# A change to a kernel

A Trainium2 kernel in raw Bass. Each change is traced through the code before it is run; then its result is given, and at the end why.

## The inputs

From the reference program:

~~~python
D_MODEL = 1024
BATCH = 1
SEQ = 512
DEPTH = 2
N_MIXERS = 2
SB_HEADS = 16
SB_HEAD_DIM = D_MODEL // SB_HEADS
Q_BLOCK = 128
HG_EXPAND = 128
HG_HEADS = D_MODEL // HG_EXPAND
HG_KEY_DIM = HG_EXPAND
HG_VAL_DIM = D_MODEL // HG_HEADS
HG_CHUNK = 64
D_FF = 4 * D_MODEL
N_SB = (DEPTH + N_MIXERS - 1) // N_MIXERS
N_HG = DEPTH // N_MIXERS
EPS = 1e-6
CHUNK = 64
CONV_K = 4
GLA_HEADS = 4
GLA_DK = 64
GLA_DV = 128
GLA_QK = GLA_HEADS * GLA_DK
GLA_WIDTH = GLA_HEADS * GLA_DV
GLA_GATE_RANK = 16
GLA_GATE_TEMP = 16.0
DIFF_HEADS = 4
DIFF_DH = 64
DIFF_DV = 2 * DIFF_DH
DIFF_QK = DIFF_HEADS * 2 * DIFF_DH
DIFF_WIDTH = DIFF_HEADS * DIFF_DV
MIX_WIDTH = GLA_WIDTH + DIFF_WIDTH
GLA_CONV_WIDTH = 2 * GLA_QK + GLA_WIDTH
SPLIT_SIZES = (GLA_QK, GLA_QK, GLA_WIDTH, GLA_GATE_RANK, GLA_WIDTH,
               DIFF_QK, DIFF_QK, DIFF_WIDTH, DIFF_WIDTH)
IN_WIDTH = 2 * GLA_QK + 2 * GLA_WIDTH + GLA_GATE_RANK + 2 * DIFF_QK + 2 * DIFF_WIDTH
_drawn_inputs = setup_inputs
def setup_inputs(seed=0):
    out = dict(first_inputs(seed))
    for name, value in second_inputs(seed + 1).items():
        if name != "x":
            out[name + "_2"] = value
    return out
def setup_inputs(seed=0):
    import zlib
    import numpy as np
    out = dict(_drawn_inputs(seed))
    spreads = {}
    factors = {'norm_gains': 2.988,
     'sb_q_gain': 8.0,
     'sb_k_gain': 8.0,
     'hg_norm_gain': 8.0,
     'b_ada_2': 3.701,
     'norm_g_2': 8.0,
     'w_gk_2': 3.286,
     'b_gk_2': 8.0,
     'gla_norm_g_2': 8.0,
     'qn_g_2': 8.0,
     'kn_g_2': 8.0,
     'lam_q1_2': 8.0,
     'lam_k1_2': 8.0,
     'lam_q2_2': 6.952,
     'lam_k2_2': 8.0,
     'diff_norm_g_2': 8.0}
    for name, (base, spread) in spreads.items():
        noise = np.random.default_rng([zlib.crc32(name.encode()), seed]).standard_normal(out[name].shape)
        drawn = base * np.exp(spread * noise) if base else spread * noise
        out[name] = __import__('jax').numpy.asarray(drawn.astype(out[name].dtype))
    for name, factor in factors.items():
        out[name] = (out[name] * factor).astype(out[name].dtype)
    return out
~~~

## The kernel

This version passes the check below. Parts that the changes do not touch are left out, as marked.

~~~python
import math
from contextlib import ExitStack
import numpy as np
import concourse.bass as bass
from concourse import mybir
P = 128
SEQ = 512
D_MODEL = 1024
KT = D_MODEL // P
ST = SEQ // P
D_FF = 4 * D_MODEL
FH = D_FF // 2 // P
EPS = 1e-6
LAM_INIT = [0.8 - 0.6 * math.exp(-0.3 * l) for l in range(2)]
NEG = -1e30
DH = 64
PAIRS = D_MODEL // P
HG_HEADS = D_MODEL // P
CHUNK = 64
NCH = SEQ // CHUNK
DIFF_HEADS = 4
GLA_PAIRS = 2
# ... lines 23 to 31 left out
T_ATT = 0
T_ATT_O = T_ATT + 3 * PAIRS
# ... lines 34 to 43 left out
GLA_Q, GLA_K, GLA_V, GLA_R, GLA_Z, DIFF_Q, DIFF_K, DIFF_V, DIFF_Z = 0, 256, 512, 1024, 1040, 1552, 2064, 2576, 3088
B2_COLUMNS = [GLA_R]
for _p in range(GLA_PAIRS):
    B2_COLUMNS += [GLA_Q + P * _p, GLA_K + P * _p, GLA_V + 2 * P * _p, GLA_V + 2 * P * _p + P, GLA_Z + 2 * P * _p,
# ... lines 48 to 56 stand in the diff
    at, n = {}, 0
    for name, width in [("ng00", KT), ("ng01", KT), ("ng10", KT), ("ng11", KT), ("qg", 1), ("kg", 1), ("hgg", 1),
                        ("c", KT)]:
        at[name] = n
# ... lines 61 to 68 left out
class At:
    def __init__(self, rep, j=None, body=0):
        if isinstance(j, int):
            rep, j = rep + j * body, None
        self.rep, self.j, self.body = rep, j, body
    def __add__(self, k):
        return At(self.rep + k, self.j, self.body)
    def of(self, mul, add=0):
        v = self.rep * mul + add
        return v if self.j is None else self.j * (self.body * mul) + v
# ... lines 79 to 81 left out
    def map(self, mul, add=0):
        return At(self.rep * mul + add, self.j, self.body * mul)
def build_program(nc, stream, ada_w, x_in, vecs_in, mats_in, lvmask_in, wgk_in, y_out):
    with ExitStack() as ctx:
        def sb(name, shape, dt):
            return ctx.enter_context(nc.sbuf_tensor(name, shape, dt))
        def psum(name, shape):
            return ctx.enter_context(nc.psum_tensor(name, shape, F32))
        def sem(name):
            return ctx.enter_context(nc.semaphore(name))
        x = sb("x", [P, KT, SEQ], F32)
        h_hi = sb("h_hi", [P, KT, SEQ], F32R)
        h_lo = sb("h_lo", [P, KT, SEQ], F32R)
        raw = sb("raw", [P, RAW, KT, P], F32)
        w_hi = sb("w_hi", [P, 2, KT, P], F32R)
        w_lo = sb("w_lo", [P, 2, KT, P], F32R)
        a_hi0 = sb("a_hi0", [P, KT, SEQ], F32R)
# ... lines 99 to 105 stand in the diff
        sml = sb("sml", [P, 64], F32)
        acc = sb("acc", [P, SEQ], F32)
        wgk = sb("wgk", [GATE_RANK, 2, 2 * P], F32)
        scr = sb("scr", [P, 17, SEQ], F32)
        with nc.sbuf_tensor("a_hi1", [P, KT, SEQ], F32R) as a_hi1, nc.sbuf_tensor("a_lo1", [P, KT, SEQ], F32R) as a_lo1:
            pass
        scr2 = sb("scr2", [P, 16, SEQ], F32)
        def a_hi(k):
            return a_hi0[:, k] if k < KT else a_hi1[:, k - KT]
# ... lines 115 to 124 stand in the diff
        whi_ready = sem("whi_ready")
        wlo_ready = sem("wlo_ready")
        tile_used = sem("tile_used")
        x_ready = sem("x_ready")
# ... lines 129 to 138 left out
        matr_ready = sem("matr_ready")
# ... lines 140 to 142 left out
        def ev(name):
            if name not in s:
                s[name] = sem(name)
            return s[name]
        def vec(name, k=0):
            return vecs[:, VC[name] + k:VC[name] + k + 1]
# ... lines 149 to 158 left out
        def split_hi(act, t):
            act.wait_ge(raw_in[raw_slot(t)], raw_count(t))
            if t.rep >= 2:
                act.wait_ge(tile_used, t.of(1, -1))
            nc.scalar.activation(w_hi[:, t.rep % 2], raw[:, raw_slot(t)], ACT.Copy).then_inc(whi_ready, 1)
        def split_lo(pool, t):
            pool.wait_ge(whi_ready, t.of(1, 1))
            nc.gpsimd.tensor_tensor(w_lo[:, t.rep % 2], raw[:, raw_slot(t)], w_hi[:, t.rep % 2].bitcast(F32),
                                    ALU.subtract).then_inc(wlo_ready, 1)
        def gemm(pe, t, o, rhs, kts, first, last, waits=None, free=None):
            pe.wait_ge(wlo_ready, t.of(1, 1))
            if free:
                pe.wait_ge(*free)
            bank = ps_g[o % 2]
            for n, (k, kk) in enumerate(kts):
                if waits is not None:
                    waits(pe, k)
                hi, lo = rhs(k)
                for m, (w, r) in enumerate([(w_hi, hi), (w_hi, lo), (w_lo, hi)]):
                    ins = nc.tensor.matmul(bank[:], w[:, t.rep % 2, kk], r, start=(first and n == 0 and m == 0),
                                           stop=(last and n == len(kts) - 1 and m == 2))
            if kts[-1][1] == KT - 1:
                ins.then_inc(tile_used, 1)
        def h_rhs(k):
# ... lines 183 to 185 left out
        ALL = [(k, k) for k in range(KT)]
        H1, H2 = ALL[:KT // 2], ALL[KT // 2:]
        def absolute(dst, src):
            return nc.vector.tensor_scalar(dst.bitcast(I32), src.bitcast(I32), 0x7FFFFFFF, None, ALU.bitwise_and)
# ... lines 190 to 230 left out
        def lo_part(dve, n, k, shift):
            dve.wait_ge(hhi_ready, KT * n + k + 1)
            hi = h_hi[:, k].bitcast(F32)
            nc.vector.scalar_tensor_tensor(h_lo[:, k], tmp_x[k % 2], shift(k), hi, ALU.add,
                                           ALU.subtract).then_inc(h_ready, 1)
# ... lines 236 to 238 left out
        def resid_dve(dve, t, d, r, q, gate=None, squares=True, down=False, nxt=None):
            dve.wait_ge(tile_used, t.of(1, 1))
            xd, bank = x[:, d.v], ps_g[(d if down else t).rep % 2][:]
            if down:
                dve.wait_ge(x_ready, r.v)
                nc.vector.tensor_tensor(tmp_x[0], bank, rstd_x, ALU.mult).then_inc(scaled, 1)
                dve.wait_ge(scaled, r.of(1, 1 - (KT if r.rep < 3 * KT else 2 * KT)))
                nc.vector.tensor_tensor(xd, tmp_x[0], xd, ALU.add).then_inc(x_ready, 1)
            elif gate is None:
                nc.vector.tensor_tensor(xd, bank, xd, ALU.add).then_inc(x_ready, 1)
            else:
                nc.vector.scalar_tensor_tensor(xd, bank, gate(d), xd, ALU.mult, ALU.add).then_inc(x_ready, 1)
# ... lines 251 to 254 left out
        def sum_dve(dve, q):
            dve.wait_ge(xsq_ready, q.of(1, 1))
            dve.wait_ge(acc_ready, q.v)
            nc.vector.tensor_tensor(acc[:], acc[:], xsq[q.rep % 2], ALU.add).then_inc(acc_ready, 1)
# ... lines 259 to 265 left out
        def prologue_act(act):
            c3 = small[:, 16:24]
            act.wait_ge(matr_ready, 3)
            act.activation(c3, c3, ACT.Exp, scale=-1.0).then_inc(csil_act, 1)
            act.wait_ge(csil_act, 1)
            act.activation(c3, c3, ACT.Ln, bias=1.0).then_inc(csil_act, 1)
            act.wait_ge(csil_dve, 1)
            act.activation(c3, small[:, 24:32], ACT.Exp).then_inc(csil_act, 1)
        class Unit:
            def __init__(self, name, mat, width, sq, rstd):
                self.mat, self.width, self.sq, self.rstd = mat, width, sq, rstd
                self.sq_ready, self.stat_ready = sem(name + "_sq_ready"), sem(name + "_stat_ready")
                self.ln_done, self.rstd_ready = sem(name + "_ln_done"), sem(name + "_rstd_ready")
            def act_square(self, act, n, src):
                if n.rep:
                    act.wait_ge(self.stat_ready, n.v)
                act.activation(self.sq, src, ACT.Square).then_inc(self.sq_ready, 1)
            def pe_stat(self, pe, n):
                pe.wait_ge(self.sq_ready, n.of(1, 1))
                if n.rep:
                    pe.wait_ge(self.ln_done, n.v)
                nc.tensor.matmul(ps_s[:], mats[:, self.mat], self.sq, start=True,
                                 stop=True).then_inc(self.stat_ready, 1)
            def act_rstd(self, act, n, used, k):
                act.wait_ge(self.stat_ready, n.of(1, 1))
                if n.rep:
                    act.wait_ge(used, k)
                act.activation(self.rstd, ps_s[:], ACT.Ln, bias=small[:, 0:1],
                               scale=1.0 / self.width).then_inc(self.ln_done, 1)
# ... lines 295 to 314 stand in the diff
                self.abs_ready, self.exp_done = sem(name + "_abs_ready"), sem(name + "_exp_done")
                self.ln_ready, self.ready = sem(name + "_ln_ready"), sem(name + "_ready")
            def dve_abs(self, dve, n, src):
                if n.rep:
                    dve.wait_ge(self.ready, n.v)
                absolute(self.buf, src).then_inc(self.abs_ready, 1)
            def act(self, act, n):
                act.wait_ge(self.abs_ready, n.of(1, 1))
                act.activation(self.buf, self.buf, ACT.Exp, scale=-1.0).then_inc(self.exp_done, 1)
                act.wait_ge(self.exp_done, n.of(1, 1))
                act.activation(self.buf, self.buf, ACT.Ln, bias=1.0).then_inc(self.ln_ready, 1)
            def dve_min(self, dve, n, src, dst):
# ... lines 327 to 396 stand in the diff
            drain = a and not g
            def free(i):
# ... lines 399 to 456 stand in the diff
                    act.wait_ge(lam_dot, 1)
# ... lines 458 to 502 stand in the diff
            ins.then_inc(au_ready, 1)
        def att_qk_dve(dve, g, k, dst, gain):
            dve.wait_ge(att_unit.rstd_ready, g.of(2, k + 1))
# ... lines 506 to 540 stand in the diff
            with eng.Fori(0, (n - 4) // 2) as j:
                for k in range(2):
                    step(eng, At(k + 3, j, 2), At(k + 2, j, 2), At(k + 1, j, 2))
# ... lines 544 to 549 left out
        def out_begun_pe(pe, T, R, ready, kts):
            for d in range(2):
                gemm(pe, At(T + d), T + d, a_rhs, kts, False, True, ready)
            for d in range(2, KT):
                gemm(pe, At(T + d), T + d, a_rhs, ALL, True, True, None, (x_ready, R + d - 1))
# ... lines 555 to 561 left out
        def out_pool(pool, T, last=False):
# ... lines 563 to 632 left out
        def ffn_act(act, m, T, n, R, Q, nxt=None):
            for half in range(2):
                for quarter in (2 * half, 2 * half + 1):
                    dst = a_hi0 if quarter % 2 == 0 else a_hi1
# ... lines 637 to 677 left out
        def ffn_dve(dve, m, T, n, R, Q, nxt=None):
            dve.wait_ge(nrstd_ready, n + 1)
            clear_acc(dve, n)
            for half in range(2):
                for quarter in (2 * half, 2 * half + 1):
                    hi, lo = (a_hi0, a_lo0) if quarter % 2 == 0 else (a_hi1, a_lo1)
                    for j in quarter_loop(dve, m, quarter):
                        for k in range(4):
# ... lines 686 to 695 left out
                            nc.vector.tensor_tensor(lo[:, at], s_b[k % 2], hi[:, at].bitcast(F32),
                                                    ALU.subtract).then_inc(a_ready, 1)
# ... lines 698 to 702 left out
            nc.vector.tensor_tensor(mod[:, m], ps_t[:, 0:MOD_TILES], vecs[:, VC[f"b_ada{m}"]:VC[f"b_ada{m}"] + MOD_TILES],
                                    ALU.add).then_inc(mod_ready, 1)
            dve.wait_ge(mod_ready, 2 * m + 1)
            g = vecs[:, VC[f"norm_g{m}"]:VC[f"norm_g{m}"] + KT]
            nc.vector.scalar_tensor_tensor(mod[:, m, KT:2 * KT], mod[:, m, KT:2 * KT], 1.0, g, ALU.add,
                                           ALU.mult).then_inc(mod_ready, 1)
            dve.wait_ge(mod_ready, 2 * m + 2)
        kk, bb, hv, qq, sg = ([scr[:, 2 * i + k] for k in range(2)] for i in range(5))
        ls_b, lf_b, u1_b, hsq_b, hrstd_b, u0_b = (scr[:, 10 + i] for i in range(6))
        u_b, kf_b, ot_b = [u0_b, u1_b], u0_b, hsq_b
# ... lines 713 to 719 stand in the diff
        hd_ready, he_ready, hqk_ready, hlev_ready, hsel_done = (ev("hd_ready"), ev("he_ready"), ev("hqk_ready"),
                                                                ev("hlev_ready"), ev("hsel_done"))
        heb_ready, hqr_ready, hinter_ready, hsi_ready = ev("heb_ready"), ev("hqr_ready"), ev("hinter_ready"), ev("hsi_ready")
        hpv_ready, hot_ready, hog_ready, hohi_ready, holo_ready, hzero = (
            ev("hpv_ready"), ev("hot_ready"), ev("hog_ready"), ev("hohi_ready"), ev("holo_ready"), ev("hzero"))
        def blocks(ap, n):
            return ap.rearrange("p (b n) -> p b n", n=n)
        ORDER_HG = [NL - 1] + list(range(NL - 1))
        def hg_level_pe(pe, a, n):
            l = ORDER_HG[n]
            if n == 0:
                pe.wait_ge(hk_ready, a.of(1, 1))
                pe.wait_ge(hq_ready, a.of(1, 1))
# ... lines 733 to 742 left out
            for i in range(ST):
# ... lines 744 to 748 left out
                ins = nc.tensor.matmul(out, k[:, ts], rhs, start=True, stop=True)
            ins.then_inc(hlev_ready, 1)
        def hg_inter_pe(pe, a):
            def part(bank, col, k, j):
# ... lines 753 to 758 left out
            part(2, 3, kv_b[:, 0:P], 2).then_inc(hinter_ready, 1)
            pe.wait_ge(hsel_done, a.of(NL, 7))
            part(0, 0, kv_b[:, P:2 * P], 3)
            part(0, 1, kv_b[:, 2 * P:3 * P], 3).then_inc(hinter_ready, 1)
        INTER = {(0, 1): 0, (1, 2): 1, (2, 3): 2, (0, 2): 3, (1, 3): 4, (0, 3): 5}
        def hg_pv_pe(pe, a):
            pe.wait_ge(hsel_done, a.of(8, 8))
            pe.wait_ge(hsi_ready, a.of(2, 2))
            pe.wait_ge(h_turn.done, a.of(1, 1))
            pe.wait_ge(hot_ready, a.v)
            for i in range(ST):
                for j in range(i, ST):
                    s = sd_b[:, P * i:P * i + P] if i == j else si_b[:, P * INTER[i, j]:P * INTER[i, j] + P]
                    ins = nc.tensor.matmul(ps_o[:, P * j:P * j + P], hv[a.rep % 2][:, P * i:P * i + P], s,
# ... lines 773 to 775 left out
        def hg_pe(pe, g, a, b):
# ... lines 777 to 779 left out
            drain = a and not g
# ... lines 781 to 821 left out
        def hg_front_act(act, g, part):
# ... lines 823 to 830 left out
            else:
                n = g.map(3, part - 1)
                dst, done = (qq[par], hqe_ready) if part == 2 else (sg[par], hsg_ready)
# ... lines 834 to 869 left out
        def hg_front_dve(dve, g, part, stage=0):
# ... lines 871 to 1021 left out
        FIRST_TILE = {it: 1 + 6 * it[1] if it[0] == "gla" else 1 + 6 * GLA_PAIRS + 4 * it[1] for it in ITEMS}
# ... lines 1023 to 1036 left out
        BACK = {("gla", "gla"): {0: [("decay",)], 1: [("decay2",)], 2: [("turn", 0)], 4: [("turn", 1)],
# ... lines 1038 to 1049 left out
        def schedule():
# ... lines 1051 to 1053 left out
            for it in ITEMS + [None]:
# ... lines 1055 to 1062 left out
                if before:
                    back = BACK[before[0], it[0] if it else "diff"]
# ... lines 1065 to 1089 left out
        def parity(it):
            return ITEMS.index(it) % 2
        res = [[scr[:, 6 * i + k] for k in range(6)] for i in range(2)]
        cv_b, bls_b, gx_b, glr_b = [scr[:, 12], scr[:, 13]], scr[:, 14], scr[:, 15], scr[:, 16]
        gb_b = [scr2[:, 0], scr2[:, 1]]
        bsq_b, brstd_b, bot_b, bvT_b = (scr2[:, 2 + i] for i in range(4))
        dec_b, ktok_b, vtok_b = scr2[:, 6], scr2[:, 7], [scr2[:, 8], scr2[:, 9]]
# ... lines 1097 to 1103 stand in the diff
                                                                ev("cv_done"), ev("dv_ready"))
        glr_ready, gate_ready, gx_ready, gb_ready = ev("glr_ready"), ev("gate_ready"), ev("gx_ready"), ev("gb_ready")
        gdec_ready, gdec_exp, gdec_end, gk_ready = ev("gdec_ready"), ev("gdec_exp"), ev("gdec_end"), ev("gk_ready")
        gu_ready, gs_ready, go_ready = ev("gu_ready"), ev("gs_ready"), ev("go_ready")
        ds_ready, dmask_ready, dmax_ready, dneg_ready, dexp_ready = (ev("ds_ready"), ev("dmask_ready"),
                                                                     ev("dmax_ready"), ev("dneg_ready"), ev("dexp_ready"))
# ... lines 1110 to 1139 left out
        def b2_pe(pe, l):
            T = T_B2 + l * B2_TILES
            for s in STEPS:
# ... lines 1143 to 1154 left out
                elif s[0] == "out":
                    d, k0, k1 = s[1:]
# ... lines 1157 to 1166 left out
                elif s[0] == "turn":
                    src = {"k": res[parity(it)][1], 0: res[parity(it)][2], 1: res[parity(it)][3], "v": bvT_b}[s[1]]
# ... lines 1169 to 1177 left out
                    for i in range(ST):
                        ts = slice(P * i, P * i + P)
                        ins = nc.tensor.transpose(ps_t[:, ts], src[:, ts], mats[:, M_ID])
                    ins.then_inc(b_turn.turned, 1)
                elif s[0] == "update":
                    pe.wait_ge(b_turn.done, nth(TURNS, ("k", it), l).v + 1)
                    for c in range(NCH):
                        r = slice(CHUNK * (c % 2), CHUNK * (c % 2) + CHUNK)
                        for m in range(2):
                            ins = nc.tensor.matmul(
# ... lines 1188 to 1190 left out
                                skip_group_check=True)
                    ins.then_inc(gu_ready, 1)
                elif s[0] == "read":
# ... lines 1194 to 1197 left out
                    for m in range(2):
                        r = slice(DH * m, DH * m + DH)
                        for c in range(NCH):
                            cs = slice(CHUNK * c, CHUNK * c + CHUNK)
                            ins = nc.tensor.matmul((ps_o if m == 0 else ps_z[2])[:, cs], st_b[r, P * c:P * c + P],
# ... lines 1203 to 1212 left out
                elif s[0] == "attn":
# ... lines 1214 to 1216 left out
                    for i in range(j + 1):
                        ts = slice(P * i, P * i + P)
                        ins = nc.tensor.transpose(ps_z[2][:, ts], p_b[j % 2][0][:, ts], mats[:, M_ID])
# ... lines 1220 to 1227 left out
        def b2_act(act, l):
            T = T_B2 + l * B2_TILES
# ... lines 1230 to 1307 left out
        def b2_dve(dve, l):
            T = T_B2 + l * B2_TILES
            for s in STEPS:
# ... lines 1311 to 1344 left out
                elif s[0] == "stat":
                    n = nth(STATS, s[1:], l).v
                    src = stat_src(s[1], it, l)[0]
# ... lines 1348 to 1367 left out
                elif s[0] == "turn":
                    dst = {"k": ktok_b, 0: vtok_b[0], 1: vtok_b[1], "v": res[parity(it)][2]}[s[1]]
# ... lines 1370 to 1420 left out
        def b2_pool(pool, l):
            T = T_B2 + l * B2_TILES
            for s in STEPS:
# ... lines 1424 to 1427 left out
                elif s[0] == "decay":
# ... lines 1429 to 1432 left out
                    nc.gpsimd.tensor_tensor(blocks(dec_b, CHUNK), g,
                                            g[:, :, CHUNK - 1:CHUNK].to_broadcast([P, NCH, CHUNK]),
                                            ALU.subtract).then_inc(gdec_ready, 1)
# ... lines 1436 to 1439 left out
        def _(sp):
# ... lines 1441 to 1446 left out
            sp.dma_start(mats[:], mats_in.rearrange("p (m f) -> p m f", f=P)).then_inc(mats_in_sem, 16)
# ... lines 1448 to 1464 left out
                sp.wait_ge(x_ready, UPDATES - KT + k + 1)
                sp.dma_start(y_out[k], x[:, k]).then_inc(y_done, 16)
            sp.wait_ge(y_done, 16 * KT)
# ... lines 1468 to 1474 stand in the diff
            ffn_pe(pe, 1, T_MLP1, 3, 4 * KT, 4 * KT)
            for l in range(2):
                norm_pe(pe, 4 + l)
                b2_pe(pe, l)
                out_begun_pe(pe, T_B2 + l * B2_TILES + B2_TILES - KT, (6 + l) * KT,
                             lambda e, k: e.wait_ge(bolo_ready, (l + 1) * N_BACK), ALL[KT - 1:])
# ... lines 1481 to 1503 left out
        def _(dve):
            nc.vector.memset(acc[:], 0.0).then_inc(acc_zero, 1)
            nc.vector.memset(small[:, 0:1], EPS).then_inc(matr_ready, 1)
            dve.wait_ge(vecs_in_sem, 16)
            nc.vector.tensor_scalar(small[:, 1:2], vec("kg"), float(DH) ** -0.5, None, ALU.mult).then_inc(matr_ready, 1)
            c = vecs[:, VC["c"]:VC["c"] + KT]
            absolute(small[:, 16:24], c).then_inc(matr_ready, 1)
            for l in range(2):
# ... lines 1512 to 1515 left out
                nc.vector.tensor_tensor(sml[:, 52 + 2 * l:54 + 2 * l], q, k, ALU.mult).then_inc(matr_ready, 1)
            dve.wait_ge(csil_act, 2)
            nc.vector.scalar_tensor_tensor(small[:, 24:32], c, 0.0, small[:, 16:24], ALU.min,
                                           ALU.subtract).then_inc(csil_dve, 1)
            dve.wait_ge(acc_zero, 1)
            for k in range(KT):
# ... lines 1522 to 1528 stand in the diff
            dve.wait_ge(csil_act, 4)
            for l in range(2):
                nc.vector.tensor_scalar(sml[:, 60:61], sml[:, 56 + 2 * l:57 + 2 * l], LAM_INIT[l], None,
                                        ALU.add).then_inc(lam_ready, 1)
                dve.wait_ge(lam_ready, 2 * l + 1)
                nc.vector.tensor_tensor(sml[:, 48 + l:49 + l], sml[:, 57 + 2 * l:58 + 2 * l], sml[:, 60:61],
                                        ALU.subtract).then_inc(lam_ready, 1)
# ... lines 1536 to 1541 left out
            nc.vector.memset(scr2[:, 4:9], 0.0).then_inc(hzero, 1)
# ... lines 1543 to 1564 left out
def lay_out(np, a):
# ... lines 1566 to 1568 left out
    def ffn(w1, w2):
        out = []
        for half in range(2):
            out.append(tiles(w1, [half * FH * P + P * i for i in range(FH)]))
            rows = w2[half * FH * P:(half + 1) * FH * P]
# ... lines 1574 to 1586 left out
    def col(v):
# ... lines 1588 to 1593 left out
    for l in range(2):
        lam = np.stack([a[f"lam_{n}_2"][l] for n in ("q1", "k1", "q2", "k2")], 1)
        vecs += [col(a["norm_g_2"][l]), col(a["b_ada_2"][l]),
                 np.concatenate([col(a["conv_w_2"][l, j]) for j in range(4)], 1), col(a["b_gk_2"][l]),
                 col(a["gla_norm_g_2"][l]), twice(a["qn_g_2"][l]), twice(a["kn_g_2"][l]), col(a["diff_norm_g_2"][l]),
# ... lines 1599 to 1605 stand in the diff
    wgk = a["w_gk_2"].transpose(1, 0, 2)
    names = ["weights", "ada_weights", "x_tiles", "vectors", "squares", "level_masks", "gate_weights"]
    parts = [stream, ada, a["x"][0].T.reshape(KT, P, SEQ), vecs, mats, lvmask, wgk]
    return {n: np.ascontiguousarray(v) for n, v in zip(names, parts)}
# ... lines 1610 to 1624 left out
~~~

## The check

Each version is built for the chip and then run in the instruction-level simulator with its race detector on. The run must end, and the outputs must be finite and agree with the reference within bounds. A version can fail by a data race, a semaphore race, a deadlock, NaN or inf, wrong values, a read of memory that it has not written, or a refusal by the build. The simulator fills memory that was never written with NaN and refuses most reads of bytes that still belong to an earlier tile.

## Change 1, to the kernel above

~~~diff
--- before.py
+++ after.py
@@ -48,9 +48,8 @@
                    GLA_Z + 2 * P * _p + P]
 for _h in range(DIFF_HEADS):
     B2_COLUMNS += [m + P * _h for m in (DIFF_Q, DIFF_K, DIFF_V, DIFF_Z)]
-M_ONES, M_HEADS, M_ID, M_NEGTRI, M_NEGONE, M_MASK = range(6)
-R_ID, R_NEGTRI, R_NEGONE, R_MASK = range(4)
-N_MATS = 6
+M_ONES, M_HEADS, M_ID, M_PAST, M_KEEP = range(5)
+N_MATS = M_KEEP + ST
 LEVELS = [64, 32, 16, 8, 4, 2, 1]
 NL = len(LEVELS) + 1
 def vector_columns():
@@ -99,7 +98,6 @@
         a_lo0 = sb("a_lo0", [P, KT, SEQ], F32R)
         vecs = sb("vecs", [P, NVEC], F32)
         mats = sb("mats", [P, N_MATS, P], F32)
-        mats_r = sb("mats_r", [P, 4, P], F32R)
         lvmask = sb("lvmask", [P, NL, P], I32)
         mod = sb("mod", [P, 2, MOD_TILES], F32)
         small = sb("small", [P, 32], F32)
@@ -115,10 +113,10 @@
         def a_lo(k):
             return a_lo0[:, k] if k < KT else a_lo1[:, k - KT]
         ps_g = [psum(f"ps_g{i}", [P, SEQ]) for i in range(2)]
-        ps_z = [psum(f"ps_z{i}", [P, SEQ]) for i in range(3)]
+        ps_zt = ctx.enter_context(nc.psum_tensor("ps_zt", [P, 4, SEQ], F32))
+        ps_z, ps_t = [ps_zt[:, i] for i in range(3)], ps_zt[:, 3]
         ps_o = psum("ps_o", [P, SEQ])
         ps_s = psum("ps_s", [P, SEQ])
-        ps_t = psum("ps_t", [P, SEQ])
         vecs_in_sem, mats_in_sem, late_in = sem("vecs_in_sem"), sem("mats_in_sem"), sem("late_in")
         x_in_sem = [sem(f"x_in{k}") for k in range(KT)]
         raw_in = [sem(f"raw_in{i}") for i in range(RAW)]
@@ -295,20 +293,23 @@
                 act.wait_ge(self.ln_done, n.of(1, 1))
                 act.activation(self.rstd, self.rstd, ACT.Exp, scale=-0.5).then_inc(self.rstd_ready, 1)
         class Turn:
-            def __init__(self, name):
+            def __init__(self, name, bank):
+                self.bank = bank
                 self.src_ready, self.turned, self.done = (sem(name + "_src_ready"), sem(name + "_turned"),
                                                           sem(name + "_done"))
-            def pe(self, pe, n, src, ready=None):
+            def pe(self, pe, n, src, ready=None, free=None):
                 pe.wait_ge(*(ready or (self.src_ready, n.of(1, 1))))
                 if n.rep:
                     pe.wait_ge(self.done, n.v)
+                if free:
+                    pe.wait_ge(*free)
                 for i in range(ST):
-                    ins = nc.tensor.transpose(ps_t[:, i * P:(i + 1) * P], src[:, i * P:(i + 1) * P],
+                    ins = nc.tensor.transpose(self.bank[:, i * P:(i + 1) * P], src[:, i * P:(i + 1) * P],
                                               mats[:, M_ID])
                 ins.then_inc(self.turned, 1)
             def dve(self, dve, n, dst):
                 dve.wait_ge(self.turned, n.of(1, 1))
-                nc.vector.tensor_copy(dst, ps_t[:]).then_inc(self.done, 1)
+                nc.vector.tensor_copy(dst, self.bank[:]).then_inc(self.done, 1)
         class LogSig:
             def __init__(self, name, buf):
                 self.buf = buf
@@ -327,70 +328,55 @@
                 dve.wait_ge(self.ln_ready, n.of(1, 1))
                 return nc.vector.scalar_tensor_tensor(dst, src, 0.0, self.buf, ALU.min,
                                                       ALU.subtract).then_inc(self.ready, 1)
-        Z_AT = [(0, 0), (1, 0), (2, 0), (1, 384)]
-        Z_W = [512, 512, 256]
-        DIAG = [[0], [0, 384], [0]]
         qn, kn, vtok = [scr[:, 0], scr[:, 1]], [scr[:, 2], scr[:, 3]], [scr[:, 4], scr[:, 5]]
         sq_b, rstd_b, vT_b = scr[:, 6], scr[:, 7], scr[:, 8]
-        e_b = [scr[:, 9 + c, 0:Z_W[c]] for c in range(3)]
-        sp_b = [scr2[:, 3 + c, 0:Z_W[c]] for c in range(3)]
-        w_b = [scr2[:, 11 + c, 0:Z_W[c]] for c in range(3)]
-        sp_hi = [a_hi1[:, c, 0:Z_W[c]] for c in range(3)]
-        sp_lo = [a_lo1[:, c, 0:Z_W[c]] for c in range(3)]
+        wt_b = scr2[:, 0:8].rearrange("p (h i) t -> p h i t", h=2)
+        e_b = [scr2[:, 8 + 2 * j:10 + 2 * j] for j in range(ST)]
+        z_bank = [ps_zt[:, 0:2], ps_zt[:, 2:4]]
+        Z_SIDE = [0, 1, 1, 0]
+        Z_ORDER = [3, 2, 0, 1]
         att_unit = Unit("att", M_HEADS, DH, sq_b, rstd_b)
-        att_turn = Turn("att_v")
+        att_turn = Turn("att_v", ps_o)
         au_ready = ev("au_ready")
         qk_ready, z_ready, abs_ready, e_done, l_ready = (ev("qk_ready"), ev("z_ready"), ev("abs_ready"),
                                                          ev("e_done"), ev("l_ready"))
-        sp_done, sphi_ready, splo_ready = ev("sp_done"), ev("sphi_ready"), ev("splo_ready")
-        tri_ready, wexp_ready, pv_ready = ev("tri_ready"), ev("wexp_ready"), ev("pv_ready")
+        sp_ready, sum_ready, arg_ready, wexp_ready = ev("sp_ready"), ev("sum_ready"), ev("arg_ready"), ev("wexp_ready")
+        wt_turned, wt_past, wt_diag, pv_ready = ev("wt_turned"), ev("wt_past"), ev("wt_diag"), ev("pv_ready")
         ohi_ready, olo_ready = ev("ohi_ready"), ev("olo_ready")
-        def att_z(pe, a, h):
-            H = a.map(2, h)
-            pe.wait_ge(qk_ready, a.of(2, 2))
-            if H.rep:
-                pe.wait_ge(wexp_ready, H.of(3))
-            rows = slice(DH * h, DH * h + DH)
-            for i in (0, 1, 3, 2):
-                c, col = Z_AT[i]
-                w = SEQ - P * i
-                nc.tensor.matmul(ps_z[c][:, col:col + w], kn[a.rep % 2][rows, P * i:P * i + P],
-                                 qn[a.rep % 2][rows, P * i:SEQ], start=(i != 3), stop=False, skip_group_check=True)
-                ins = nc.tensor.matmul(ps_z[c][:, col:col + P], mats_r[:, R_ID], mats_r[:, R_MASK], start=False,
-                                       stop=False, skip_group_check=True)
-                if i != 1:
-                    ins.then_inc(z_ready, 1)
-        def att_tri(pe, a, h):
-            H = a.map(2, h)
-            def add(i, j, last=False):
-                (ci, coli), (cj, colj) = Z_AT[i], Z_AT[j]
-                w, col = SEQ - P * j, coli + P * (j - i)
-                for n, part in enumerate((sp_hi, sp_lo)):
-                    ins = nc.tensor.matmul(ps_z[ci][:, col:col + w], mats_r[:, R_NEGTRI if i == j else R_NEGONE],
-                                           part[cj][:, colj:colj + w], start=False, stop=last and n == 1,
+        def unit(a, j, add=0):
+            return a.of(ST, Z_ORDER.index(j) + add)
+        def past_copies(a, j):
+            return a.of(ST - 1, len([k for k in Z_ORDER[:Z_ORDER.index(j) + 1] if k]))
+        def att_z(pe, a, j):
+            w = P * (j + 1)
+            if Z_ORDER.index(j) == 0:
+                pe.wait_ge(qk_ready, a.of(2, 2))
+            if Z_ORDER.index(j) >= 2 or a.rep:
+                pe.wait_ge(wt_diag, unit(a, j, -1))
+                pe.wait_ge(wt_past, past_copies(a, {3: 0, 2: 1, 0: 3, 1: 2}[j]) if j in (0, 1) else
+                           past_copies(a + -1, {3: 0, 2: 1}[j]))
+            for h in range(2):
+                rows = slice(DH * h, DH * h + DH)
+                ins = nc.tensor.matmul(z_bank[Z_SIDE[j]][:, h, 0:w], qn[a.rep % 2][rows, P * j:P * j + P],
+                                       kn[a.rep % 2][rows, 0:w], start=True, stop=True)
+            ins.then_inc(z_ready, 1)
+        def att_wt(pe, a, j):
+            pe.wait_ge(wexp_ready, unit(a, j, 1))
+            for h in range(2):
+                for i in range(j + 1):
+                    ins = nc.tensor.transpose(z_bank[Z_SIDE[j]][:, h, P * i:P * i + P], e_b[j][:, h, P * i:P * i + P],
+                                              mats[:, M_ID])
+            ins.then_inc(wt_turned, 1)
+        def att_pv(pe, b):
+            pe.wait_ge(wt_diag, b.of(ST, ST))
+            pe.wait_ge(wt_past, b.of(ST - 1, ST - 1))
+            pe.wait_ge(att_turn.done, b.of(1, 1))
+            for i in range(ST):
+                for h in range(2):
+                    ins = nc.tensor.matmul(ps_o[DH * h:DH * h + DH, P * i:SEQ],
+                                           vtok[b.rep % 2][:, P * i + DH * h:P * i + DH * h + DH],
+                                           wt_b[:, h, i, P * i:SEQ], start=(i == 0), stop=(i == ST - 1),
                                            skip_group_check=True)
-                return ins
-            pe.wait_ge(splo_ready, H.of(3, 1))
-            add(0, 0)
-            pe.wait_ge(splo_ready, H.of(3, 2))
-            for i, j in ((0, 1), (0, 3), (1, 1), (1, 3), (3, 3)):
-                add(i, j)
-            pe.wait_ge(splo_ready, H.of(3, 3))
-            add(0, 2, True).then_inc(tri_ready, 1)
-            add(1, 2, True).then_inc(tri_ready, 1)
-            add(2, 2)
-            add(2, 3, True).then_inc(tri_ready, 1)
-        def att_pv(pe, a, h):
-            H = a.map(2, h)
-            pe.wait_ge(wexp_ready, H.of(3, 3))
-            pe.wait_ge(att_turn.done, a.of(1, 1))
-            if H.rep:
-                pe.wait_ge(olo_ready, H.v)
-            for i in range(ST):
-                c, col = Z_AT[i]
-                w = SEQ - P * i
-                ins = nc.tensor.matmul(ps_o[:, P * i:SEQ], vtok[a.rep % 2][:, P * i:P * i + P],
-                                       w_b[c][:, col:col + w], start=(i == 0), stop=(i == ST - 1))
             ins.then_inc(pv_ready, 1)
         def att_pe(pe, g, a, b):
             t = g.map(3, T_ATT) if g else None
@@ -399,58 +385,72 @@
                 return (au_ready, t.of(1, i - 1)) if t.rep + i >= 2 else None
             def out(d, k0, k1):
                 gemm(pe, At(T_ATT_O + d), T_ATT_O + d, a_rhs, ALL[k0:k1], k0 == 0, False,
-                     lambda e, k: e.wait_ge(olo_ready, 2 * k + 2), (au_ready, 3 * PAIRS - 1 + d) if k0 == 0 else None)
+                     lambda e, k: e.wait_ge(olo_ready, k + 1), (au_ready, 3 * PAIRS - 1 + d) if k0 == 0 else None)
             waits = h_waits(0) if g and g.rep == 0 else None
+            if a: att_z(pe, a, 3)
             if g: gemm(pe, t, t.rep, h_rhs, H1, True, False, waits, free(0))
             if drain: out(0, 0, 3)
-            if a: att_z(pe, a, 0)
-            if b: att_pv(pe, b, 1)
-            if b and not a:
-                out(0, 6, 7)
-                out(1, 6, 7)
+            if b: att_wt(pe, b, 1)
             if g: gemm(pe, t, t.rep, h_rhs, H2, False, True, waits)
+            if drain: out(0, 3, 6)
+            if a: att_z(pe, a, 2)
+            if b: att_pv(pe, b)
             if waits:
                 norm_pe(pe, 0)
                 nc.tensor.matmul(ps_t[:, 0:4], mats[:, M_ONES], sml[:, 52:56], start=True, stop=True
                                  ).then_inc(lam_dot, 1)
-            if drain: out(0, 3, 6)
-            if a: att_turn.pe(pe, a, vT_b, (au_ready, a.of(3, 3)))
             if g: gemm(pe, t + 1, t.rep + 1, h_rhs, H1, True, False, waits, free(1))
             if drain: out(1, 0, 3)
-            if a: att_tri(pe, a, 0)
+            if a: att_wt(pe, a, 3)
             if g: att_unit.pe_stat(pe, g.map(2))
             if g: gemm(pe, t + 1, t.rep + 1, h_rhs, H2, False, True)
             if drain: out(1, 3, 6)
+            if a: att_wt(pe, a, 2)
+            if a: att_z(pe, a, 0)
+            if a: att_turn.pe(pe, a, vT_b, (au_ready, a.of(3, 3)), (olo_ready, a.v) if a.rep else None)
+            if g: gemm(pe, t + 2, t.rep, h_rhs, H1, True, False, None, free(2))
+            if drain: out(0, 6, 7)
+            if g: att_unit.pe_stat(pe, g.map(2, 1))
             if a: att_z(pe, a, 1)
-            if a: att_pv(pe, a, 0)
-            if g: gemm(pe, t + 2, t.rep, h_rhs, ALL, True, True, None, free(2))
-            if g: att_unit.pe_stat(pe, g.map(2, 1))
-            if a: att_tri(pe, a, 1)
-        def att_softplus_act(act, a, h):
-            H = a.map(2, h)
-            for c in range(3):
-                act.wait_ge(abs_ready, H.of(3, c + 1))
-                act.activation(e_b[c], e_b[c], ACT.Exp, scale=-1.0).then_inc(e_done, 1)
-                act.wait_ge(e_done, H.of(3, c + 1))
-                act.activation(e_b[c], e_b[c], ACT.Ln, bias=1.0).then_inc(l_ready, 1)
-        def att_wexp_act(act, a, h):
-            H = a.map(2, h)
-            if H.rep:
-                act.wait_ge(pv_ready, H.v)
-            for c in range(3):
-                act.wait_ge(tri_ready, H.of(3, c + 1))
-                act.activation(w_b[c], ps_z[c][:, 0:Z_W[c]], ACT.Exp).then_inc(wexp_ready, 1)
-        def att_ohi_act(act, a, h):
-            rows = slice(DH * h, DH * h + DH)
-            act.wait_ge(pv_ready, a.of(2, h + 1))
-            act.activation(a_hi0[rows, a.v], ps_o[rows, :], ACT.Copy).then_inc(ohi_ready, 1)
+            if drain: out(1, 6, 7)
+            if a: att_wt(pe, a, 0)
+            if g: gemm(pe, t + 2, t.rep, h_rhs, H2, False, True)
+        def att_abs_act(act, a, j):
+            w = P * (j + 1)
+            act.wait_ge(z_ready, unit(a, j, 1))
+            if a.rep:
+                act.wait_ge(wt_turned, unit(a, j, 1 - ST))
+            act.activation(e_b[j][:, :, 0:w], z_bank[Z_SIDE[j]][:, :, 0:w], ACT.Abs).then_inc(abs_ready, 1)
+        def att_log_act(act, a, j):
+            e = e_b[j][:, :, 0:P * (j + 1)]
+            act.wait_ge(abs_ready, unit(a, j, 1))
+            act.activation(e, e, ACT.Exp, scale=-1.0).then_inc(e_done, 1)
+            act.wait_ge(e_done, unit(a, j, 1))
+            act.activation(e, e, ACT.Ln, bias=1.0).then_inc(l_ready, 1)
+        def att_wexp_act(act, a, j):
+            e = e_b[j][:, :, 0:P * (j + 1)]
+            act.wait_ge(arg_ready, unit(a, j, 1))
+            act.activation(e, e, ACT.Exp).then_inc(wexp_ready, 1)
+        def att_past_act(act, a, j):
+            act.wait_ge(wt_turned, unit(a, j, 1))
+            act.wait_ge(pv_ready, a.v)
+            src = z_bank[Z_SIDE[j]][:, :, 0:P * j].rearrange("p h (i t) -> p h i t", t=P)
+            act.activation(wt_b[:, :, 0:j, P * j:P * j + P], src, ACT.Copy).then_inc(wt_past, 1)
+        def att_ohi_act(act, b):
+            act.wait_ge(pv_ready, b.of(1, 1))
+            act.activation(a_hi0[:, b.v], ps_o[:], ACT.Copy).then_inc(ohi_ready, 1)
         def att_act(act, g, a, b):
             t = g.map(3, T_ATT) if g else None
+            if b: att_wexp_act(act, b, 1)
+            if a: att_abs_act(act, a, 3)
             if g: split_hi(act, t + 1)
             elif a: split_hi(act, At(T_ATT_O + 1))
-            if a: att_softplus_act(act, a, 0)
-            if b: att_ohi_act(act, b, 1)
-            if g: split_hi(act, t + 2)
+            if a: att_log_act(act, a, 3)
+            if b: att_past_act(act, b, 1)
+            if a: att_abs_act(act, a, 2)
+            if a: att_log_act(act, a, 2)
+            if a: att_wexp_act(act, a, 3)
+            if b: att_ohi_act(act, b)
             if g:
                 if g.rep == 0:
                     rstd_act(act, 0)
@@ -458,45 +458,49 @@
                     act.activation(sml[:, 56:60], ps_t[:, 0:4], ACT.Exp).then_inc(csil_act, 1)
                 act.wait_ge(au_ready, t.of(1, 1))
                 att_unit.act_square(act, g.map(2), qn[g.rep % 2])
-            if a: att_wexp_act(act, a, 0)
+                split_hi(act, t + 2)
+            if a: att_past_act(act, a, 3)
+            if a: att_wexp_act(act, a, 2)
             if g: att_unit.act_rstd(act, g.map(2), qk_ready, g.of(2))
-            if g: split_hi(act, t + 3)
             if g:
                 act.wait_ge(au_ready, t.of(1, 2))
                 att_unit.act_square(act, g.map(2, 1), kn[g.rep % 2])
-            if a: att_softplus_act(act, a, 1)
-            if a: att_ohi_act(act, a, 0)
+            if a: att_past_act(act, a, 2)
+            if a: att_abs_act(act, a, 0)
+            if a: att_log_act(act, a, 0)
+            if g: split_hi(act, t + 3)
+            if a: att_wexp_act(act, a, 0)
             if g: att_unit.act_rstd(act, g.map(2, 1), qk_ready, g.of(2, 1))
-            if a: att_wexp_act(act, a, 1)
-        def att_abs_dve(dve, a, h):
-            H = a.map(2, h)
-            if H.rep:
-                dve.wait_ge(sp_done, H.of(3))
-            for c in range(3):
-                dve.wait_ge(z_ready, H.of(3, c + 1))
-                absolute(e_b[c], ps_z[c][:, 0:Z_W[c]]).then_inc(abs_ready, 1)
-        def att_sp_dve(dve, a, h):
-            H = a.map(2, h)
-            if H.rep:
-                dve.wait_ge(splo_ready, H.of(3))
-                dve.wait_ge(tri_ready, H.of(3))
-            for c in range(3):
-                dve.wait_ge(l_ready, H.of(3, c + 1))
-                nc.vector.scalar_tensor_tensor(sp_b[c], ps_z[c][:, 0:Z_W[c]], 0.0, e_b[c], ALU.max,
-                                               ALU.add).then_inc(sp_done, 1)
-                dve.wait_ge(sp_done, H.of(3, c + 1))
-                nc.vector.tensor_copy(sp_hi[c], sp_b[c]).then_inc(sphi_ready, 1)
-        def att_olo_dve(dve, a, h):
-            rows = slice(DH * h, DH * h + DH)
-            dve.wait_ge(ohi_ready, a.of(2, h + 1))
-            nc.vector.tensor_tensor(a_lo0[rows, a.v], ps_o[rows, :], a_hi0[rows, a.v].bitcast(F32),
+            if a: att_abs_act(act, a, 1)
+            if a: att_log_act(act, a, 1)
+        def att_unit_dve(dve, a, j):
+            w = P * (j + 1)
+            z, e = z_bank[Z_SIDE[j]][:, :, 0:w], e_b[j]
+            dve.wait_ge(l_ready, unit(a, j, 1))
+            nc.vector.scalar_tensor_tensor(e[:, :, 0:w], z, 0.0, e[:, :, 0:w], ALU.max,
+                                           ALU.add).then_inc(sp_ready, 1)
+            dve.wait_ge(sp_ready, unit(a, j, 1))
+            keep = mats[:, M_KEEP:M_KEEP + ST].rearrange("p i t -> p (i t)")[:, SEQ - w:SEQ]
+            for h in range(2):
+                back = e[:, h, 0:w][:, ::-1]
+                nc.vector.tensor_tensor_scan(back, keep[:, ::-1], back, 0.0, ALU.mult, ALU.add).then_inc(sum_ready, 1)
+            dve.wait_ge(sum_ready, a.of(2 * ST, 2 * Z_ORDER.index(j) + 2))
+            nc.vector.tensor_tensor(e[:, :, 0:w], z, e[:, :, 0:w], ALU.subtract).then_inc(arg_ready, 1)
+        def att_diag_dve(dve, a, j):
+            dve.wait_ge(wt_turned, unit(a, j, 1))
+            dve.wait_ge(pv_ready, a.v)
+            nc.vector.tensor_tensor(wt_b[:, :, j, P * j:P * j + P], z_bank[Z_SIDE[j]][:, :, P * j:P * j + P],
+                                    mats[:, M_PAST].unsqueeze(1).to_broadcast([P, 2, P]), ALU.mult).then_inc(wt_diag, 1)
+        def att_olo_dve(dve, b):
+            dve.wait_ge(ohi_ready, b.of(1, 1))
+            nc.vector.tensor_tensor(a_lo0[:, b.v], ps_o[:], a_hi0[:, b.v].bitcast(F32),
                                     ALU.subtract).then_inc(olo_ready, 1)
         def att_u_dve(dve, g, i, dst):
             t = g.map(3, i)
             dve.wait_ge(tile_used, t.of(1, 1))
             dve.wait_ge(nrstd_ready, 1)
             if g.rep >= 2 and i < 2:
-                dve.wait_ge(z_ready, g.of(6, -6))
+                dve.wait_ge(z_ready, g.of(ST, -ST))
             if g.rep >= 1 and i == 2:
                 dve.wait_ge(att_turn.turned, g.v)
             ins = nc.vector.tensor_tensor(dst, ps_g[t.rep % 2][:], rstd_x, ALU.mult)
@@ -506,35 +510,30 @@
             dve.wait_ge(au_ready, g.of(3, k + 1))
             nc.vector.scalar_tensor_tensor(dst, dst, gain, rstd_b, ALU.mult, ALU.mult).then_inc(qk_ready, 1)
         def att_dve(dve, g, a, b):
-            if a: att_abs_dve(dve, a, 0)
-            if a: att_sp_dve(dve, a, 0)
-            if b: att_olo_dve(dve, b, 1)
+            if a: att_u_dve(dve, a, 2, vT_b)
+            if b: att_diag_dve(dve, b, 1)
+            if a: att_unit_dve(dve, a, 3)
+            if g: att_u_dve(dve, g, 0, qn[g.rep % 2])
+            if a: att_unit_dve(dve, a, 2)
+            if a: att_diag_dve(dve, a, 3)
+            if b: att_olo_dve(dve, b)
+            if g: att_u_dve(dve, g, 1, kn[g.rep % 2])
+            if g: att_qk_dve(dve, g, 0, qn[g.rep % 2], vec("qg"))
+            if a: att_diag_dve(dve, a, 2)
             if a:
                 if a.rep >= 2:
-                    dve.wait_ge(pv_ready, a.of(2, -2))
+                    dve.wait_ge(pv_ready, a.of(1, -1))
                 att_turn.dve(dve, a, vtok[a.rep % 2])
-            if g: att_u_dve(dve, g, 0, qn[g.rep % 2])
-            if g: att_u_dve(dve, g, 1, kn[g.rep % 2])
-            if a: att_abs_dve(dve, a, 1)
-            if g: att_qk_dve(dve, g, 0, qn[g.rep % 2], vec("qg"))
-            if a: att_sp_dve(dve, a, 1)
-            if a: att_olo_dve(dve, a, 0)
+            if a: att_unit_dve(dve, a, 0)
+            if a: att_diag_dve(dve, a, 0)
             if g: att_qk_dve(dve, g, 1, kn[g.rep % 2], small[:, 1:2])
-            if g: att_u_dve(dve, g, 2, vT_b)
-        def att_splo_pool(pool, a, h):
-            H = a.map(2, h)
-            for c in range(3):
-                pool.wait_ge(sphi_ready, H.of(3, c + 1))
-                nc.gpsimd.tensor_tensor(sp_lo[c], sp_b[c], sp_hi[c].bitcast(F32),
-                                        ALU.subtract).then_inc(splo_ready, 1)
+            if a: att_unit_dve(dve, a, 1)
         def att_pool(pool, g, a, b):
             t = g.map(3, T_ATT) if g else None
-            if g: split_lo(pool, t + 1)
+            if g:
+                for i in range(3):
+                    split_lo(pool, t + (i + 1))
             elif a: split_lo(pool, At(T_ATT_O + 1))
-            if a: att_splo_pool(pool, a, 0)
-            if g: split_lo(pool, t + 2)
-            if g: split_lo(pool, t + 3)
-            if a: att_splo_pool(pool, a, 1)
         def pipelined(eng, step, n):
             for i in range(3):
                 step(eng, At(i), At(i - 1) if i else None, At(i - 2) if i > 1 else None)
@@ -713,7 +712,7 @@
         d_b, e2_b, qp_b, kp_b = ([scr2[:, 2 * i + k] for k in range(2)] for i in range(4))
         sd_b, si_b = scr2[:, 8], scr2[:, 9:11].rearrange("p a s -> p (a s)")
         eb_b, kle_b, qr_b, kl_b, kv_b = (scr2[:, 11 + i] for i in range(5))
-        h_ls, h_turn, h_unit = LogSig("h_ls", ls_b), Turn("h_v"), Unit("h_unit", M_ONES, P, hsq_b, hrstd_b)
+        h_ls, h_turn, h_unit = LogSig("h_ls", ls_b), Turn("h_v", ps_t), Unit("h_unit", M_ONES, P, hsq_b, hrstd_b)
         hu_ready = ev("hu_ready")
         hkf_ready, hk_ready, hb_ready = ev("hkf_ready"), ev("hk_ready"), ev("hb_ready")
         hqe_ready, hq_ready, hsg_ready = ev("hqe_ready"), ev("hq_ready"), ev("hsg_ready")
@@ -1097,7 +1096,7 @@
         st_b = scr2[:, 10:12].rearrange("p a s -> p (a s)")
         at_b = scr2[:, 6:10]
         p_b = [[scr2[:, 10 + 2 * j + m] for m in range(2)] for j in range(2)]
-        b_ls, b_turn = LogSig("b_ls", bls_b), Turn("b_turn")
+        b_ls, b_turn = LogSig("b_ls", bls_b), Turn("b_turn", ps_t)
         b_unit = Unit("b_unit", M_HEADS, DH, bsq_b, brstd_b)
         cv_first = ev("cv_first")
         bstd_used, bexp_ready, bres_ready, cv_done, dv_ready = (ev("bstd_used"), ev("bexp_ready"), ev("bres_ready"),
@@ -1468,7 +1467,7 @@
         @block.tensor
         def _(pe):
             pipelined(pe, att_pe, PAIRS)
-            out_begun_pe(pe, T_ATT_O, 0, lambda e, k: e.wait_ge(olo_ready, 2 * PAIRS), ALL[KT - 1:])
+            out_begun_pe(pe, T_ATT_O, 0, lambda e, k: e.wait_ge(olo_ready, PAIRS), ALL[KT - 1:])
             ffn_pe(pe, 0, T_MLP0, 1, KT, 2 * KT)
             pipelined(pe, hg_pe, HG_HEADS)
             out_begun_pe(pe, T_HG_O, 3 * KT, lambda e, k: e.wait_ge(holo_ready, k + 1), ALL[KT - 1:])
@@ -1522,7 +1521,6 @@
                 early_lo(dve, 0, k, GAIN[0])
                 sum_dve(dve, At(k))
             dve.wait_ge(mats_in_sem, 16)
-            nc.vector.tensor_copy(mats_r[:], mats[:, M_ID:M_ID + 4]).then_inc(matr_ready, 1)
             clear_acc(dve, 0)
             dve.wait_ge(csil_act, 3)
             nc.vector.tensor_tensor(csil, c, small[:, 16:24], ALU.mult).then_inc(csil_dve, 1)
@@ -1599,7 +1597,8 @@
                  np.concatenate([lam, np.zeros_like(lam)])]
     vecs = np.concatenate(vecs, 1)
     r, c = np.arange(P)[:, None], np.arange(P)[None, :]
-    mats = np.stack([r == r + 0 * c, r // DH == c // DH, r == c, -1.0 * (r >= c), -1.0 * (r == r + 0 * c), NEG * (r >= c)],
+    keep = [P * i + c != SEQ - P - 1 + r for i in range(ST)]
+    mats = np.stack([r == r + 0 * c, r // DH == c // DH, r == c, r < c] + keep,
                     1).astype(np.float32).reshape(P, N_MATS * P)
     masks = [(r // (2 * n) == c // (2 * n)) & (r // n % 2 == 0) & (c // n % 2 == 1) for n in LEVELS] + [r == c]
     lvmask = np.stack(masks, 1).astype(np.int32).reshape(P, NL * P)
~~~

### Trace

1. Hunks, in order.
 - Constants: `mats` goes from 6 to 8 matrices (`M_PAST`=3, `M_KEEP`=4..7).
 - `mats_r` is removed.
 - `ps_zt` [P,4,SEQ] replaces `ps_z` and `ps_t`; `ps_t` is now bank 3 of it.
 - `Turn` takes a bank and an extra `free` wait; `att_turn` moves to `ps_o`.
 - Attention is rebuilt per query block j (`wt_b` scr2[0:8], `e_b` scr2[8:16]), with semaphores `sp_ready, sum_ready, arg_ready, wt_turned, wt_past, wt_diag`.
 - The PE, ACT, DVE and Pool schedules are reordered.
 - `h_turn` and `b_turn` keep `ps_t`; the `olo_ready` target halves to PAIRS.
 - The `mats_r` copy and its `matr_ready` increment go.
 - The host builds `keep`.

2. Space. PSUM has 2+4+1+1 = 8 banks. `mats` grows 1 KiB per partition and `mats_r` frees 2 KiB. `e_b[3]` ends at scr2 row 15 of 16. The host stack has 4+4 = 8 matrices, equal to `N_MATS`.

3. Does the mathematics match? For block j, w=128(j+1). The keep slice starts at SEQ-w, so its zero lies at local key 128j-1+r, which is q-1. The reversed scan computes keep*state+sp, so it restarts at key q-1 and sums softplus over keys k..q-1. The old `-1.0 * (r >= c)` gave the same sum. For j=0, r=0 there is no zero, but key < query never holds there, and `M_PAST` (r<c, key<query after the transpose) zeroes it. Masked entries have z minus a sum at least softplus(z), so their exponential is finite.

4. Is all of `wt_b` written before `att_pv` reads `wt_b[:, h, i, P*i:SEQ]`? Block (i,j) with i<j comes from the past copy, and i=j from diag. PV waits for wt_diag 4b+4 and wt_past 3b+3. Complete.

5. Accumulation in `ps_o`: h=0 writes partitions 0-63 and h=1 writes 64-127, both with start at i=0. The Trainium skill's PSUM page limits a start's clearing to the bank and the written quadrants, so the second start leaves h=0's bits. Z matmuls for the two heads use different row tiles but different banks.

6. Side 0 (banks 0,1) serves j=3 and then 0; side 1 serves 2 and then 1. For a=0, z(3) and z(2) take no release wait. z(0) wants wt_diag 1 and wt_past 1; z(1) wants 2 and 2. For a=3: z(3) wants diag 11, which is (2,0); z(2) wants diag 12 and past 9, both of (2,1); z(0) wants 13 and 10; z(1) wants 14 and 11. For a=7: 27; 28 and 21; 29 and 22; 30 and 23. Each matches the preceding reader. Transposes over z wait on wexp, which follows arg, the last z read.

7. `e_b[j]`: `att_abs_act` waits wt_turned at unit-3: for a=3, j=3 that is 9, the transpose of (2,3); for j=1 it is 12, that of (2,1). `Exp`, `Ln`, max/add, both scans and the subtraction are chained by e_done, l_ready, sp_ready and sum_ready (8a+2·index+2). `wt_b` rewrites wait pv_ready ≥ a, the PV of a-1.

8. `ps_o` sharing: turn(a) waits olo_ready ≥ a, and olo(a-1) follows ohi(a-1). PV(b) waits turn done b+1. `vtok[a%2]` is rewritten after pv_ready ≥ a-1, the PV of a-2. `qn`/`kn` rewrites wait z_ready ≥ 4g-4, the last z of g-2.

9. Bank 3 in step 0: `lam_dot` writes it and ACT reads it. The next writer is z(2) of a=0, behind qk_ready 2, which needs both rstd_ready increments from ACT work behind that read on the strict-FIFO ACT queue. Semaphores thus carry the order. The ada matmul's place is left out; the printed PE block has no call to it beside attention.

10. Can step g=4 (a=3, b=2) stall? ACT wexp(2,1) uses arg from the previous step. abs(3,3) uses z(3), first on PE. log(3,3) feeds DVE unit(3,3). PE wt(2,1) frees past(2,1) and diag(2,1), hence z(3,2) and PV(2). wexp(3,3) allows wt(3,3). DVE u(4,0) needs tile 12, finished before z(2). pe_stat needs the square after that u. Tile 13 H2 then allows u(4,1), wt(3,2) and z(3,0). olo(2) allows the turn. unit(3,0) allows wexp(3,0) and, after z(1), wt(3,0); unit(3,1) closes the step. No cycle.

11. GEMM: tile t+2 is now in halves, with only H2 incrementing `tile_used`. free(1) needs au_ready 3g; the moved `att_u_dve(dve, a, 2, vT_b)` is first on DVE. Split t+3 waits tile_used t+2. Pool keeps order t+1, t+2, t+3.

12. Drain (a=7, b=6): out k=6 waits olo_ready 7, reached by olo(6). out(0) and out(1) wait au 23 and 24. In the last step (b=7) come wt(7,1), PV(7), ohi and olo; the remaining k=7 waits 8. The closing step existed before, since the old code handled `b and not a`; its call is in left-out lines.

13. Operand rules: each DVE instruction has at most one PSUM tensor, GpSimd has none, and SBUF pairs start at partition 0. Reading two banks in one instruction is allowed on trn2. The reversed AP is legal as an element step; the builder's support for the slice is not shown.

14. `matr_ready` loses one increment. The printed wait is 3, still reached. DVE keeps its wait on `mats_in_sem` before `keep` and `M_PAST`. A left-out wait on the old total cannot be judged.

15. Do ACT past(j) and DVE diag(j) meet? Both wait only wt_turned and pv_ready, and both read the same banks at disjoint columns. Nothing orders them. The PSUM page of the Trainium skill calls read against read in one bank and quadrant a hardware collision. The bytes are disjoint and neither access writes, so a detector of conflicting accesses has no write to report; whether it also models concurrent reads is not shown. This remains open for j=1,2,3.

16. Weighing. No wrong count, unwritten read or cycle was found. The riskiest new access is the paired read of step 15: its data is settled by `wt_turned`, and later PE writes are held by `wt_diag` and `wt_past`, but the two reads stay unordered. The forecast is a pass, with a bank conflict as the main alternative.

Verdict before the run: it passes the check (chance of passing: 64 in 100).

### Result

The version failed with a data race.

~~~text
PsumBankConflict: PSUM bank conflict (core 0): DVE READ(ps_zt) and the earlier Activation READ(ps_zt) both use PSUM bank 2, partitions 0-31, and nothing orders them: the earlier instruction is Activation instruction #43 and engine DVE is only synchronized with Activation instructions through #40.
Prior Instruction I-7634 : ACT Activation wait:S[pv_ready]>=0 out=[dt.float32@scr2_set+384:[[8192, 128], [2048, 2], [512, 3], [1, 128]]] in=[dt.float32@ps_zt_set:[[2048, 128], [512, 2], [1, 384]], 0, 1, 0] func=ActivationFunctionType.Copy  update:S[wt_past]++1
Current Instruction I-11242 : DVE TensorTensor wait:S[pv_ready]>=0 out=[dt.float32@scr2_set+1920:[[8192, 128], [2048, 2], [1, 128]]] in=[dt.float32@ps_zt_set+384:[[2048, 128], [512, 2], [1, 128]], dt.float32@mats_set+384:[[1024, 128], [0, 2], [1, 128]]] op=AluOpType.mult  update:S[wt_diag]++1
~~~

## Trying a fix

Step 15 already found this fault. The prior instruction, `wt_past`, copies three blocks, so it is j=3; the current one, `wt_diag`, reads at +384 beside it. The repair can order the pair: `att_diag_dve` can wait for `past_copies(a, j)`, which covers j=1, 2 and 3.

~~~diff
--- before.py
+++ after.py
@@ -489,4 +489,6 @@
         def att_diag_dve(dve, a, j):
             dve.wait_ge(wt_turned, unit(a, j, 1))
+            if j:
+                dve.wait_ge(wt_past, past_copies(a, j))
             dve.wait_ge(pv_ready, a.v)
             nc.vector.tensor_tensor(wt_b[:, :, j, P * j:P * j + P], z_bank[Z_SIDE[j]][:, :, P * j:P * j + P],
~~~

The counts are 3a+1, 3a+2 and 3a+3 for j=3, 2, 1, so each diagonal read follows its own copy. The new risk is a cycle. Before past(3), ACT needs `att_unit_dve` of a,3, `att_u_dve` of g,0 and PV of b; before past(2), `att_unit_dve` of a,2 and `att_u_dve` of g,1; past(1) needs only the previous step's DVE work. All stand earlier on DVE than the new waits. Later faults in left-out phases remain the main risk. Chance of passing: 79 in 100.

The patched version passed the check.

The run confirms that `att_diag_dve`'s wait for `past_copies(a, j)` ends the conflict, with no deadlock; the patched version was not run on a chip. The patch cures the fault and gives up the overlap of the two reads; all else of the change stays. In the forecast, "All stand earlier on DVE" is false of PV, a TensorE instruction: what it awaits from DVE, `wt_diag` and the turn's `done`, stands earlier.

## Why change 1 failed

The deciding rule is the one in the message and in the Trainium skill's PSUM page: two engines may not use one bank and quadrant at once, and reads and disjoint columns count too.

Before the change the two engines' reads were chained. In `ps_z`, `att_sp_dve` led through `splo_ready` and `tri_ready` to `att_wexp_act`, and in `ps_o` `ohi_ready` put DVE behind ACT.

A chip would be harmed if the reads overlap: the page measured an error status and wrong data for ScalarE-read with VectorE-read.

The trace in hindsight. Step 15 found the exact pair and cited the rule that condemns it. It then set the rule aside with "a detector of conflicting accesses has no write to report", an assumption about the checker that nothing printed supports. The missing edge and the rule were enough to forecast a failure.

Step 16 added "its data is settled by `wt_turned`". That is false under the same page, where colliding readers mostly get wrong data.

Step 6 left out two values: z(3) also waits `wt_past` 8 at a=3 and 20 at a=7. Its other numbers recount correctly, as do those of steps 2 and 7. No second fault was named, and the patched version, with one wait added, showed none.

To carry over. When a change splits the evacuation of a PSUM tile between ScalarE and VectorE, check that the two reads touch different banks (or quadrants) or are ordered by semaphores, directly or through a chain. Disjoint columns and the absence of a write do not clear the pair.
